# A change to a kernel

A Trainium2 kernel in Tile. Each change is traced through the code before it is run; then its result is given, and at the end why.

## The inputs

From the reference program:

~~~python
D_MODEL = 1024
BATCH = 1
SEQ = 1024
DEPTH = 2
N_A_LAYERS = DEPTH // 2
N_B_LAYERS = DEPTH - N_A_LAYERS
MLA_HEADS = 8
QK_NOPE = 128
QK_ROPE = 64
V_HEAD = 128
Q_LORA = 512
KV_LORA = 256
ROPE_THETA = 10000.0
DIFF_HEADS = 8
DIFF_HEAD = 64
DIFF_V = 2 * DIFF_HEAD
LAMBDA_STD = 0.1
D_FF = ((8 * D_MODEL // 3 + 255) // 256) * 256
EPS = 1e-6
Q_BLOCK = 128
NEG_INF = -1e30
kernel_name = "yoco_mla_diffattn_alibi_swiglu"
_drawn_inputs = setup_inputs
def setup_inputs(seed: int = 0) -> dict:
    key = jax.random.key(seed)
    ks = jax.random.split(key, 32)
    def w(k, shape, fan_in):
        return jax.random.normal(k, shape, jnp.float32) * (fan_in ** -0.5)
    def gain(k, shape):
        return 1.0 + 0.02 * jax.random.normal(k, shape, jnp.float32)
    nA, nB = N_A_LAYERS, N_B_LAYERS
    return {
        "x": jax.random.normal(ks[0], (BATCH, SEQ, D_MODEL), jnp.float32),
        "positions": jnp.broadcast_to(jnp.arange(SEQ, dtype=jnp.int32)[None, :], (BATCH, SEQ)),
        "attn_norm": gain(ks[1], (DEPTH, D_MODEL)),
        "ffn_norm": gain(ks[2], (DEPTH, D_MODEL)),
        "final_norm": gain(ks[3], (D_MODEL,)),
        "mla_w_dq": w(ks[4], (nA, D_MODEL, Q_LORA), D_MODEL),
        "mla_q_norm": gain(ks[5], (nA, Q_LORA)),
        "mla_w_uq": w(ks[6], (nA, Q_LORA, MLA_HEADS * (QK_NOPE + QK_ROPE)), Q_LORA),
        "mla_w_dkv": w(ks[7], (nA, D_MODEL, KV_LORA + QK_ROPE), D_MODEL),
        "mla_kv_norm": gain(ks[8], (nA, KV_LORA)),
        "mla_w_ukv": w(ks[9], (nA, KV_LORA, MLA_HEADS * (QK_NOPE + V_HEAD)), KV_LORA),
        "mla_w_o": w(ks[10], (nA, MLA_HEADS * V_HEAD, D_MODEL), MLA_HEADS * V_HEAD),
        "diff_kv_norm": gain(ks[11], (D_MODEL,)),
        "diff_w_k": w(ks[12], (D_MODEL, DIFF_HEADS * 2 * DIFF_HEAD), D_MODEL),
        "diff_w_v": w(ks[13], (D_MODEL, DIFF_HEADS * DIFF_V), D_MODEL),
        "diff_w_q": w(ks[14], (nB, D_MODEL, DIFF_HEADS * 2 * DIFF_HEAD), D_MODEL),
        "diff_lambda_q1": LAMBDA_STD * jax.random.normal(ks[15], (nB, DIFF_HEAD), jnp.float32),
        "diff_lambda_k1": LAMBDA_STD * jax.random.normal(ks[16], (nB, DIFF_HEAD), jnp.float32),
        "diff_lambda_q2": LAMBDA_STD * jax.random.normal(ks[17], (nB, DIFF_HEAD), jnp.float32),
        "diff_lambda_k2": LAMBDA_STD * jax.random.normal(ks[18], (nB, DIFF_HEAD), jnp.float32),
        "diff_subln": gain(ks[19], (nB, DIFF_V)),
        "diff_w_o": w(ks[20], (nB, DIFF_HEADS * DIFF_V, D_MODEL), DIFF_HEADS * DIFF_V),
        "ffn_w_gate_up": w(ks[21], (DEPTH, D_MODEL, 2 * D_FF), D_MODEL),
        "ffn_w_down": w(ks[22], (DEPTH, D_FF, D_MODEL), D_FF),
    }
def setup_inputs(seed=0):
    import zlib
    import numpy as np
    out = dict(_drawn_inputs(seed))
    spreads = {}
    factors = {'attn_norm': 4.331,
     'final_norm': 8.993,
     'mla_q_norm': 8.0,
     'mla_kv_norm': 8.0,
     'diff_kv_norm': 3.66,
     'diff_lambda_k2': 3.642,
     'diff_subln': 39.089,
     'ffn_norm': 8.0,
     'diff_lambda_q1': 3.07,
     'diff_lambda_k1': 4.261}
    for name, (base, spread) in spreads.items():
        noise = np.random.default_rng([zlib.crc32(name.encode()), seed]).standard_normal(out[name].shape)
        drawn = base * np.exp(spread * noise) if base else spread * noise
        out[name] = __import__('jax').numpy.asarray(drawn.astype(out[name].dtype))
    for name, factor in factors.items():
        out[name] = (out[name] * factor).astype(out[name].dtype)
    return out
~~~

## The kernel

This version passes the check below. Parts that the changes do not touch are left out, as marked.

~~~python
from contextlib import ExitStack
from itertools import chain
import numpy as np
import concourse.bass as bass
import concourse.tile as tile
from concourse import mybir
from concourse.masks import make_identity
from concourse._compat import with_exitstack
F32 = mybir.dt.float32
F32R = mybir.dt.float32r
I32 = mybir.dt.int32
AF = mybir.ActivationFunctionType
ALU = mybir.AluOpType
AX = mybir.AxisListType
PSUM = bass.MemoryType.PSUM
DRAM = bass.MemoryType.DRAM
P = 128
D = 1024
# ... lines 19 to 53 left out
        part = (rest // unit) * unit
        out.append(float(part))
        rest -= part
        grid -= 7
    return out
class Lazy:
    def __init__(self, tile_, ap):
        self.tile, self.ap = tile_, ap
    def __getitem__(self, key):
        return Lazy(self.tile, self.ap[key])
    @property
    def shape(self):
        return self.ap.shape
    def rearrange(self, *a, **k):
        return Lazy(self.tile, self.ap.rearrange(*a, **k))
    def bitcast(self, dtype):
        return Lazy(self.tile, self.ap.bitcast(dtype))
    def to_broadcast(self, shape):
        return Lazy(self.tile, self.ap.to_broadcast(shape))
    def unsqueeze(self, axis):
        return Lazy(self.tile, self.ap.unsqueeze(axis))
    def settle(self):
        t = self.tile
        if t.real is None:
            t.real = t.place.tile(t.shape, t.dtype, t.name)
        base = t.real if t.dtype == self.ap.dtype else t.real.bitcast(self.ap.dtype)
        return bass.AP(base.tensor, self.ap.offset, self.ap.ap)
class Held:
    def __init__(self, ring, kind, shape=None, dtype=None, name=None):
        self.ring, self.kind, self.shape, self.dtype, self.name = ring, kind, shape, dtype, name
        self.place, self.real, self.left, self.end = None, None, 0, 0.0
class Place:
    def __init__(self, pool, tag):
        self.pool, self.tag, self.last = pool, tag, None
    def tile(self, shape, dtype, name):
        self.last = self.pool.real.tile(shape, dtype, name=name, tag=self.tag, bufs=1)
        return self.last
class Pool:
    def __init__(self, plan, real, bufs, space):
        self.plan, self.real, self.bufs, self.space = plan, real, bufs, space
        self.places, self.turn, self.rings = {}, {}, {}
    def tile(self, shape, dtype, name, tag=None, bufs=None):
        if self.space == DRAM or tag is None:
            return self.real.tile(shape, dtype, name=name)
        places = self.tag(tag, bufs)
        if not self.plan.on:
            i = self.turn[tag] = (self.turn.get(tag, -1) + 1) % len(places)
            return places[i].tile(shape, dtype, name)
        made, ring = self.rings.get(tag, (None, None))
        if made is not self.plan.log:
            ring = Ring(self.plan, places)
            self.rings[tag] = self.plan.log, ring
        return self.plan.ask(ring, shape, dtype, name)
    def borrow(self, tag, places):
        self.tag(tag).extend(places)
    def tag(self, tag, bufs=None):
        if tag not in self.places:
            self.places[tag] = [Place(self, f"{tag}.{i}") for i in range(bufs or self.bufs)]
        return self.places[tag]
class Ring:
    def __init__(self, plan, places, most=None):
        self.n, self.most = len(places), most or {}
        self.waiting, self.held, self.places, self.psum = {}, {"before": 0}, [], places[0].pool.space == PSUM
        for p in places:
            plan.hold(self, p)
    def free_at(self, t):
        k = t.kind
        first = self.waiting[k][: len(self.places)]
        if t not in first or self.held[k] + first.index(t) >= self.most.get(k, 99):
            return None
        kept = sum(1 for q, w in self.waiting.items() if q != k and w and not self.held[q])
        if len(self.places) - first.index(t) <= (kept if self.n > 1 else 0):
            return None
        return min(at for at, _ in self.places)
    def take(self, t):
        i = min(range(len(self.places)), key=lambda i: self.places[i][0])
        t.place = self.places.pop(i)[1]
        self.waiting[t.kind].remove(t)
        self.held[t.kind] += 1
    def give(self, t):
# ... lines 134 to 140 stand in the diff
    SELF = {"tensor": 0.0, "vector": 0.13, "scalar": 0.15, "gpsimd": 0.15}
    def __init__(self, tc):
        self.tc, self.nc, self.on, self.rank, self.log, self.shapes = tc, tc.nc, False, 0, None, {}
        for e in self.ENGINES:
            setattr(self, e, _Engine(self, e))
    def start(self, dram):
        self.on, self.ops, self.log, self.direct, self.rank, self.stream, self.dram = True, [], {}, {}, 0, "main", dram
    def hold(self, ring, place):
        t = Held(ring, "before")
        if place.last is not None:
            t = self.direct.setdefault(place.last.tensor.name, t)
        else:
            self.direct[id(place)] = t
        t.ring, t.place = ring, place
        ring.held["before"] += 1
    def ask(self, ring, shape, dtype, name, kind=None):
        kind = kind or self.stream
        t = Held(ring, kind, shape, dtype, name)
        ring.waiting.setdefault(kind, []).append(t)
        ring.held.setdefault(kind, 0)
        key = (tuple(shape), dtype)
        if key not in self.shapes:
            self.shapes[key] = self.dram.real.tile(shape, dtype, name="shape")
        return Lazy(t, self.shapes[key])
    @staticmethod
    def region(ap, on_chip):
        size = mybir.dt.size(ap.dtype)
        dims = list(ap.ap)
        if not on_chip:
            return (0, 1, ap.offset * size, (ap.offset + sum((n - 1) * s for s, n in dims) + 1) * size)
        row = mybir.dt.size(ap.tensor.dtype)
        for n in ap.tensor.shape[1:]:
            row *= n
        p, f = divmod(ap.offset * size, row)
        return (p, p + dims[0][1], f, f + (sum((n - 1) * s for s, n in dims[1:]) + 1) * size)
    def record(self, engine, name, args, kw):
        op = Op()
        op.engine, op.n, op.rank = engine, len(self.ops), self.rank
        op.after, op.before, op.tiles, op.ready = set(), [], [], 0.0
        old = lambda a: a.settle() if isinstance(a, Lazy) and a.tile.real is not None else a
        args, kw = [old(a) for a in args], {k: old(a) for k, a in kw.items()}
        aps = [a for a in chain(args, kw.values()) if isinstance(a, (Lazy, bass.AP))]
        outs = [a for k, a in kw.items() if k in ("out", "accum_out")]
        if "out" not in kw:
            outs.insert(0, args[0])
        if name == "tensor_tensor_reduce":
            outs.append(args[-1])
        for a in aps:
            writes = any(a is o for o in outs)
            if isinstance(a, Lazy):
                t = key = a.tile
                r = self.region(a.ap, True)
            else:
                key = a.tensor.name
                r = self.region(a, a.space != DRAM)
                t = None if a.space == DRAM else self.direct.setdefault(key, Held(None, "before"))
            if t is not None and t not in op.tiles:
                op.tiles.append(t)
                t.left += 1
            keep = []
            for e in self.log.setdefault(key, []):
                q, w, other = e
                meet = q[0] < r[1] and r[0] < q[1] and q[2] < r[3] and r[2] < q[3]
                if meet and (w or writes) and other is not op:
                    op.after.add(other)
                if not (writes and r[0] <= q[0] and q[1] <= r[1] and r[2] <= q[2] and q[3] <= r[3] and other is not op):
                    keep.append(e)
            keep.append((r, writes, op))
            self.log[key] = keep
        shape = lambda a: a.ap if isinstance(a, Lazy) else a
        n = 1
        for s in outs[0].shape[1:]:
# ... lines 213 to 219 stand in the diff
        op.call = call
# ... lines 221 to 243 stand in the diff
        while len(order) < len(self.ops):
            best = None
# ... lines 246 to 252 stand in the diff
                            at = None if f is None or at is None else max(at, f)
                    if at is not None:
                        mine.append((at, op))
                if mine:
                    first = min(at for at, _ in mine)
                    at, op = min((c for c in mine if c[0] <= first + 1e-6), key=lambda c: (c[1].rank, c[1].n))
                    if best is None or at < best[0]:
                        best = at, op
# ... lines 261 to 267 stand in the diff
                t.left -= 1
                t.end = max(t.end, end + op.late)
                if t.left == 0 and t.ring is not None:
                    t.ring.give(t)
            for o in op.before:
                o.ready = max(o.ready, end + (op.late if o.engine != op.engine or op.engine == "sync" else self.SELF[op.engine]))
                left[o] -= 1
                if not left[o]:
                    ready[o.engine].append(o)
            order.append(op)
        self.on = False
        with self.tc.manual_schedule():
            for op in order:
                op.call()
class _Engine:
    def __init__(self, plan, name):
        self._plan, self._name = plan, name
    def __getattr__(self, name):
        plan, engine = self._plan, self._name
        if plan.on:
            return lambda *args, **kw: plan.record(engine, name, args, kw)
        put = lambda a: a.settle() if isinstance(a, Lazy) else a
        real = getattr(getattr(plan.nc, engine), name)
        return lambda *args, **kw: real(*map(put, args), **{k: put(a) for k, a in kw.items()})
@with_exitstack
def trunk(ctx: ExitStack, tc: tile.TileContext, A: dict):
    nc = Plan(tc)
    def pool(name, bufs=1, stack=ctx, **kw):
        return Pool(nc, stack.enter_context(tc.tile_pool(name=name, bufs=bufs, **kw)), bufs, kw.get("space"))
    const = pool("const")
    dram = pool("dram", space=DRAM)
    mm = pool("mm", 3, space=PSUM)
    ident = const.tile([P, P], F32, name="ident")
    make_identity(tc.nc, ident)
    ones = const.tile([P, 64], F32, name="ones")
    nc.vector.memset(ones, 1.0)
    gains = const.tile([P, N_GAIN], F32, name="gains")
    warm = const.tile([P, 1], F32, name="warm")
    nc.scalar.activation(warm, ones[:, 0:1], AF.Square)
    def gain(which, k):
        c = GAINS[which] + k
        return gains[:, c : c + 1]
    rt = dict(reuse_waits="tile")
    o_hi = dram.tile([HEADS, P, S], F32R, name="o_hi")
    o_lo = dram.tile([HEADS, P, S], F32R, name="o_lo")
    h_spill = dram.tile([2, KT, P, HF], F32, name="h_spill")
    h_mid = dram.tile([2, KT, P, HF], F32, name="h_mid")
    banks = [None, {}]
    def bank(name="ps"):
        if nc.on:
            return nc.ask(banks[0], [P, HF], F32, name, banks[1].get(name))
        return mm.tile([P, HF], F32, name=name, tag="mm")
    def f32(ap):
        return ap.bitcast(F32)
    def move(dst, src):
        nc.sync.dma_start(out=f32(dst), in_=f32(src))
    def split(dst_hi, dst_lo, src, scale=1.0, sub=None):
        nc.scalar.activation(dst_hi, src, AF.Copy, scale=scale)
        if isinstance(scale, float) and scale == 1.0:
            (sub or nc.vector).tensor_tensor(dst_lo, src, f32(dst_hi), ALU.subtract)
        else:
            nc.vector.scalar_tensor_tensor(dst_lo, src, scale, f32(dst_hi), ALU.mult, ALU.subtract)
    def mm3(ps, parts):
        n = len(parts)
        for i, (lh, ll, rh, rl) in enumerate(parts):
            nc.tensor.matmul(ps, lhsT=lh, rhs=rh, start=i == 0, stop=False)
            nc.tensor.matmul(ps, lhsT=lh, rhs=rl, start=False, stop=False)
            nc.tensor.matmul(ps, lhsT=ll, rhs=rh, start=False, stop=i == n - 1)
    small = pool("small", 2)
    def rsqrt(v, w):
        y, z, t = (small.tile([P, w], F32, name=n, tag=f"{n}{w}") for n in ("rsy", "rsz", "rst"))
        nc.vector.tensor_scalar(y.bitcast(I32), v.bitcast(I32), -0.5, 1597463007.0, ALU.mult, ALU.add)
        nc.vector.tensor_tensor(z, y, y, ALU.mult)
        nc.vector.tensor_tensor(z, z, v, ALU.mult)
        nc.vector.tensor_scalar(t, z, 0.375, -1.25, ALU.mult, ALU.add)
        nc.vector.tensor_tensor(t, t, z, ALU.mult)
        nc.vector.scalar_tensor_tensor(y, t, 1.875, y, ALU.add, ALU.mult)
        nc.vector.tensor_tensor(z, y, y, ALU.mult)
        nc.vector.tensor_tensor(z, z, v, ALU.mult)
        nc.vector.tensor_scalar(z, z, -0.5, 1.5, ALU.mult, ALU.add)
# ... lines 348 to 350 left out
    z1 = pool("z1", **rt)
    def in_xa(i, s):
        return s >= 2 or i == 0
    class Tags:
        def __init__(self, where, **names):
            self.where, self.names, self.turn = where, names, {}
        def tile(self, shape, dtype, name, tag, bufs=None):
            places = self.names[tag]
            i = self.turn[tag] = self.turn.get(tag, -1) + 1
            place = places[i % len(places)]
            return self.where(place).tile(shape, dtype, name=name, tag=place, **({"bufs": 1} if place[0] == "h" else {}))
# ... lines 362 to 367 left out
    class Norm:
# ... lines 369 to 371 left out
        def add(self, src, adder=None):
            if self.ss is None:
                self.ss = self.tmp.tile([P, HF], F32, name="ss", tag="ss", bufs=2)[:, : self.width]
                nc.scalar.activation(self.ss, src, AF.Square)
            else:
                sq = self.tmp.tile([P, HF], F32, name="sq", tag=self.tag)[:, : self.width]
                nc.scalar.activation(sq, src, AF.Square)
# ... lines 379 to 382 left out
        def invert(self):
# ... lines 384 to 389 left out
            if self.eps is None:
# ... lines 391 to 415 left out
    with tc.using_default_side("right"):
        late = pool("late", stack=l0)
    krh = late.tile([P, S], F32R, name="krh")
    krl = late.tile([P, S], F32R, name="krl")
    mask = late.tile([P, S], F32, name="mask")
# ... lines 421 to 429 left out
    mm2 = pool("mm2a", 3, stack=right, space=PSUM)
    mm2.borrow("mm2", mm.tag("mx", 1))
    spare = [f"x{i}{s}" for i in (5, 6) for s in (2, 3)]
    tmpa = Tags(lambda q: {"ss": norma, "r": norma, "craw": crawp, "t": norma}.get(q) or (wa_p if q[0] == "w" else early(q)), kraw=("z5",), ss=("ss",), r=("r",), craw=("craw",),
                t=("z6", "z7", "z8", "z9", "t", "t"), xh=[q + "h" for q in spare], xl=[q + "l" for q in spare],
                y=[f"wa{part}{k}" for k in range(4, 8) for part in "hl"], rot=[q + part for q in spare for part in "hl"])
    def trig_tables():
# ... lines 437 to 452 left out
        def less(dst, src, k, c):
            nc.vector.scalar_tensor_tensor(dst, k, -c, src, ALU.mult, ALU.add)
        def near(dst, src, c):
            nc.vector.tensor_scalar(dst, src, c, MAGIC, ALU.mult, ALU.add)
# ... lines 457 to 511 left out
            split(wh[:, a:b], wl[:, a:b], raw[:, a:b], sub=nc.vector if k < 2 else nc.gpsimd)
        wa_h.append(wh)
        wa_l.append(wl)
    def norm_bank(name):
        return mm2.tile([P, HF], F32, name=name, tag="norm", bufs=1)
    def compressed(f, acc, r):
        tok = slice(f * HF, (f + 1) * HF)
        kinds = (("q", Q_LORA, 0, NQ, cqh, cql), ("kv", KV_LORA, NQ, NC_, ckh, ckl))
        norms, raws = [], []
        for which, dim, lo_n, n_t, _, _ in kinds:
            norms.append(Norm(tmpa, dim, fast=f == 1, bank=bank if f else norm_bank))
            for n in range(lo_n, lo_n + n_t):
                c = tmpa.tile([P, HF], F32, name="craw", tag="craw", bufs=6)
                nc.vector.tensor_tensor(c, acc[n], r, ALU.mult)
                norms[-1].add(c)
                raws.append(c)
        kraw = tmpa.tile([P, HF], F32, name="kraw", tag="kraw")
        nc.vector.tensor_tensor(kraw, acc[NA - 1], r, ALU.mult)
        for norm in norms:
            yield
            norm.invert()
        for norm, (which, _, lo_n, n_t, dst_h, dst_l) in zip(norms, kinds):
            yield
            rr = norm.spread()
            for n in range(n_t):
                t = tmpa.tile([P, HF], F32, name="cn", tag="t")
                nc.vector.scalar_tensor_tensor(t, raws[lo_n + n], gain(which, n), rr, ALU.mult, ALU.mult)
                split(dst_h[n][f], dst_l[n][f], t)
        m1 = tmpa.tile([P, HF], F32, name="m1", tag="t")
        m2 = tmpa.tile([P, HF], F32, name="m2", tag="t")
        nc.vector.tensor_tensor(m1[0:64], kraw[0:64], cs[0:64, tok], ALU.mult)
        nc.vector.tensor_tensor(m2[0:64], kraw[64:128], cs[64:128, tok], ALU.mult)
        nc.vector.tensor_tensor(m1[0:64], m1[0:64], m2[0:64], ALU.add)
        split(krh[0:64, tok], krl[0:64, tok], m1[0:64])
        for t in (krh, krl):
            move(t[64:128, tok], t[0:64, tok])
        yield
    def rotary(g, f, ws):
        tok = slice(f * HF, (f + 1) * HF)
        px = []
        for wh, wl in ws:
            ps = mm2.tile([P, HF], F32, name="psr", tag="mm2")
            mm3(ps, [(wh[:, k * P : (k + 1) * P], wl[:, k * P : (k + 1) * P], cqh[k][f], cql[k][f]) for k in range(NQ)])
            px.append(ps)
        for i, (sgn, a, b) in enumerate(((ALU.subtract, c4, s4), (ALU.add, s4, c4))):
            t1 = tmpa.tile([P, HF], F32, name="t1", tag="rot")
            t2 = tmpa.tile([P, HF], F32, name="t2", tag="rot")
            nc.vector.tensor_tensor(t1, px[0], a[:, tok], ALU.mult)
            nc.vector.tensor_tensor(t2, px[1], b[:, tok], ALU.mult)
            nc.gpsimd.tensor_tensor(t1, t1, t2, sgn)
            yh = tmpa.tile([P, HF], F32R, name="yh", tag="y")
            yl = tmpa.tile([P, HF], F32R, name="yl", tag="y")
            split(yh, yl, t1)
            for part, y in ((i, yh), (2 + i, yl)):
                move(qr_d[part, 4 * g : 4 * g + 4, :, tok].rearrange("h f t -> (h f) t"), y)
    def rotary_weights(g):
        ws = []
        for i in range(2):
            raw = wa_p.tile([P, NQ * P], F32, name="wrr", tag="war", bufs=3)
            nc.sync.dma_start(out=raw, in_=A["wuqr"][2 * g + i])
            wh = wa_p.tile([P, NQ * P], F32R, name="wrh", tag=f"wah{2 * g + i}")
            wl = wa_p.tile([P, NQ * P], F32R, name="wrl", tag=f"wal{2 * g + i}")
            split(wh, wl, raw)
            ws.append((wh, wl))
        return ws
    TRIG = (0, 6)
    LEAD, INV, STEP = 4, (5, 6), {(1, 2), (1, 3), (1, 4), (1, 5), (1, 6)}
    before = iter(())
    w0 = Tags(early, raw=("z0", "z1"), hi=("z2", "z3"), lo=("z4", "z5"), khi=("z6", "z7"), klo=("z8", "z9"))
    def weight(src, width, k=""):
        raw = w0.tile([P, HF], F32, "wraw", "raw")[:, :width]
        nc.sync.dma_start(out=raw, in_=src)
        wh = w0.tile([P, HF], F32R, "whi", k + "hi")[:, :width]
        wl = w0.tile([P, HF], F32R, "wlo", k + "lo")[:, :width]
        split(wh, wl, raw, sub=nc.gpsimd)
        return wh, wl
    heads = {}
    def project_early():
        st = heads[0] = {}
        st["wq"] = weight(A["wuqn"][0], NQ * P)
        st["wk"] = weight(A["wuk"][0], NC_ * P, "k")
        for nm, f in EARLY:
            ps = st[nm, f] = bank("psp")
            mm3(ps, projection(nm, f, st))
    EARLY = (("k", 0), ("q", 0), ("k", 1))
    def projection(nm, f, st):
        wh, wl = st["w" + nm]
        srch, srcl, n = (cqh, cql, NQ) if nm == "q" else (ckh, ckl, NC_)
        return [(wh[:, k * P : (k + 1) * P], wl[:, k * P : (k + 1) * P], srch[k][f], srcl[k][f]) for k in range(n)]
    for f in range(2):
        acc = [mm2.tile([P, HF], F32, name="acc", tag="mm2") for _ in range(4)] + [bank() for _ in range(3)]
        norm = Norm(tmpa, D, adder=nc.gpsimd if f else nc.vector, bank=norm_bank)
        after = []
        for k in range(KT):
            if (f, k) == TRIG:
                c4, s4, cs = trig_tables()
                causal_mask()
            if (f, k) in STEP:
                next(before, None)
            x = xt[k]
            xh = tmpa.tile([P, HF], F32R, name="xh", tag="xh")
            xl = tmpa.tile([P, HF], F32R, name="xl", tag="xl")
            split(xh, xl, x, scale=gain("attn0", k))
            for i in range(0 if k == 0 else k + LEAD, min(k + LEAD + 1, KT)):
                norm.add(xt[i])
            if k == INV[f]:
                norm.invert()
                r = norm.spread()
            if f == 0:
                after.append(load_x(1, k))
            for n in range(NA):
                cols = slice(n * P, (n + 1) * P)
                nc.tensor.matmul(acc[n], lhsT=wa_h[k][:, cols], rhs=xh, start=k == 0, stop=False)
                nc.tensor.matmul(acc[n], lhsT=wa_h[k][:, cols], rhs=xl, start=False, stop=False)
                nc.tensor.matmul(acc[n], lhsT=wa_l[k][:, cols], rhs=xh, start=False, stop=k == KT - 1)
        for _ in before:
            pass
        xt = after
        before = compressed(f, acc, r)
        next(before)
    ws = [rotary_weights(g) for g in range(2)]
    rotary(0, 0, ws[0])
    next(before), next(before)
    rotary(1, 0, ws[1])
    next(before)
    for _ in before:
        pass
    for g in range(2):
        rotary(g, 1, ws[g])
    project_early()
    nc.finish()
    right.close()
    def score_chunks(w):
        off = 128 if w == 640 else 0
        out, a = [], 0
        while a < w:
            b = min(w, a + HF - (off + a) % HF)
            out.append((a, b, off))
            a = b
        return out
    PAIRW = 2 * P
    qk = pool("qk0", 2, stack=l0, **rt)
    vp = pool("v0", 16, stack=l0, **rt)
    att = pool("att0", 2, stack=l0, **rt)
    scp = pool("sc0", 2, stack=l0, space=PSUM, **rt)
    class Transposed:
        def __init__(self, pool_):
            self.pool, self.hi, self.lo = pool_, {}, {}
        def take(self, p, qt):
            qs = slice((qt % 2) * P, (qt % 2 + 1) * P)
            for g in range(0, qt + 1, 4):
                n = min(4, qt + 1 - g)
                if g not in self.hi:
                    self.hi[g] = self.pool.tile([P, 4, PAIRW], F32R, name="pth", tag="pth", bufs=3)
                    self.lo[g] = self.pool.tile([P, 4, PAIRW], F32R, name="ptl", tag="ptl", bufs=3)
                tp = bank("tp").rearrange("p (k c) -> p k c", k=4)
                for i in range(n):
                    nc.tensor.transpose(tp[:, i, :], p[:, (g + i) * P : (g + i + 1) * P], ident)
                split(self.hi[g][:, :n, qs], self.lo[g][:, :n, qs], tp[:, :n, :])
        def values(self, ps, vh, vl, c):
            last = 2 * c + 1
            for kt in range(last + 1):
                qs = slice(P, PAIRW) if kt == last else slice(0, PAIRW)
                ph = self.hi[kt // 4 * 4][:, kt % 4, qs]
                pl = self.lo[kt // 4 * 4][:, kt % 4, qs]
                nc.tensor.matmul(ps[:, qs], lhsT=vh[kt], rhs=ph, start=kt == 0, stop=False)
# ... lines 678 to 684 left out
    def project0(h):
# ... lines 686 to 697 left out
        def proj(nm, f):
            tok = slice(f * HF, (f + 1) * HF)
            ps = st.get((nm, f))
            if ps is None:
# ... lines 702 to 723 left out
    def scores0(h, qt):
# ... lines 725 to 727 left out
        ps = scp.tile([P, S], F32, name="sc", tag="sc")
# ... lines 729 to 741 left out
        nc.scalar.activation(p[:, :w], sc, AF.Exp, bias=nmax[:, 0:1], scale=-1.0, accum_out=tot)
# ... lines 743 to 747 left out
        ps = bank("pso")[:, :PAIRW]
# ... lines 749 to 760 left out
    def out_weight(layer, n, raw=None, pair=None):
        ws = []
        for i in range(2):
            src = A[f"wo{layer}"][n, :, i * HF : (i + 1) * HF]
            if pair is not None:
                t, w = raw(src), pair()
            else:
                t = out_w.tile([P, HF], F32, "wr", "raw")
                nc.sync.dma_start(out=t, in_=src)
# ... lines 770 to 817 left out
    def attention(layer, project, scores, out, order, att, resid):
# ... lines 819 to 827 left out
        def run(*tasks, due=10**6):
            nc.rank, rank = due + 1e-6 * len(nc.ops), nc.rank
# ... lines 830 to 832 left out
            nc.rank, nc.stream = rank, "main"
        def attend(h, qts):
            trs = {}
            for qt in qts:
                nc.rank += 1
# ... lines 838 to 845 left out
        for h in range(HEADS):
            todo = project(h) if h else first
            rest += todo.get("late", ())
            tasks = [*todo["qka"], *todo["qkb"]] + ([*todo["v0"], *todo["v1"]] if h % 2 == 0 else [])
            n_qk = len(todo["qka"]) + len(todo["qkb"])
            for i, t in enumerate(tasks):
                if h or i >= FIRST[layer]:
                    run(t, due=nc.rank - (QK_DUE[layer] if i < n_qk else V_DUE[layer]))
# ... lines 854 to 857 left out
        run(*rest, due=nc.rank - LATE)
# ... lines 859 to 869 left out
    GROUPS = ((0, 1), (2, 3, 4), (5, 6, 7), (8, 9, 10))
    SLOTS = (0, 1, 2, 3, 0, 1, 2, 3, 0, 1, 2)
    def block_tail(layer, half, resid, last, side_work=None, ahead=None, meanwhile=None):
# ... lines 873 to 877 left out
        mm2 = pool(f"mmf{layer}", stack=body, space=PSUM, **rt)
# ... lines 879 to 889 left out
        def dtile(i, s):
            return xtile(*DOWN.get((i, s), (i, s)))
        def wtile():
            return [wp.tile([P, HF], F32R, name="w" + part, tag="w" + part, bufs=8) for part in "hl"]
        def raw(src=None, np_=4):
            t = wp.tile([P, HF], F32, name="wr", tag="wr", bufs=8)
            if src is not None:
                nc.sync.dma_start(out=t[:, : np_ * P], in_=src)
# ... lines 898 to 921 left out
        for n, ps in zip(range(KT - 2, KT), half.banks):
# ... lines 923 to 944 left out
        class Columns:
# ... lines 946 to 948 left out
            def block(self, i):
                if self.b[i] is None:
# ... lines 951 to 969 left out
            def get(self, i):
                while self.forms[i] is None:
                    j = next(self.order)
                    src = self.form(j)
                    w = self.np * P
                    hi, lo = (t[:, :w] for t in (self.kept[j]() if j in self.kept else wtile()))
                    split(hi, lo, src[:, :w])
                    self.forms[j] = hi, lo
                return self.forms[i]
        def product(ps, i, cols, xs, start=True):
            wh, wl = cols.get(i)
# ... lines 981 to 987 left out
        extra = {1: (("z2", "z3"), ("z4", "z5"), ("z6", "z7")), 5: (("h20", "h21"), ("h30", "h31"), ("z8", "z9")), 6: (("z10", "z11"), ("z12", "z13"), ("h60", "h70"))}
        quarters = {}
        def quarter_operands(i, src, eng):
            more = [[(hp if q[0] == "h" else zpool(q)).tile([P, HF], F32R, name=f"x{part}", tag=q) for q, part in zip(pair, "hl")] for pair in extra[i]]
            for k in range(2):
                f0, f2 = src(k), src(k + 2)
# ... lines 994 to 1001 left out
            view = lambda tiles, c: [[t[:, c] for t in pair] for pair in tiles]
            s2, s3, s4 = ([[t[:, c] for t in pair] for c in (L, R)] for pair in more)
            quarters[i] = [view(x[i][:2], L), view(x[i][2:], L), s4, view(x[i][2:], R), view(x[i][:2], R), s2, s3]
        def quarter_products(i, w0, w1, d0, d1):
# ... lines 1006 to 1011 left out
            for s in (w0, t13, t24, w1):
                w = wtile()
                c = R if s is w1 else slice(0, HF)
# ... lines 1015 to 1044 left out
        def up(p):
# ... lines 1046 to 1048 left out
            a, c, s1, s2, s5, sg, late = ([None, None] for _ in range(7))
            def step(m, i):
# ... lines 1051 to 1070 left out
                if i == 4:
# ... lines 1072 to 1075 left out
                    late[m] = [cols[m].form(i) for i in (5, 6)]
# ... lines 1077 to 1089 left out
            quarter_products(5, late[0][0], late[1][0], *s2)
# ... lines 1091 to 1094 left out
            quarter_products(6, late[0][1], late[1][1], *sg)
# ... lines 1096 to 1137 left out
        def down_last(g, xs):
            norms = [Norm(tags, D, fast=True, bank=acc_c)]
            kept = []
            for n in range(4):
# ... lines 1142 to 1162 left out
                cols.get(6)
            banks = {}
            def second(n, i, c):
                if i == 4:
                    banks[n] = acc_a() if n % 2 or meanwhile is not None else bank("pb")
# ... lines 1168 to 1172 left out
            parts = [slice(0, HF)] if meanwhile is not None else [L, R]
            steps = [(0, 4), (1, 4), (2, 4), (0, 6), (1, 6), (3, 4), (2, 6), (3, 6)]
            first, norm = iter(()), norms[0]
            later = 0 if meanwhile is not None else 1
            for c in parts:
                before, norm = norm, Norm(tags, D, fast=True, bank=acc_c, width=c.stop - c.start)
                second(*steps[0], c), second(*steps[1], c)
                before.invert()
# ... lines 1181 to 1184 left out
                r = before.spread()
                first = chain(first, last(0, h[0], r, raw) if before is norms[0] else last(1, h[1], r, raw, L))
                for s in steps[3:]:
                    second(*s, c)
                    done(*s, c, norm, nc.gpsimd if s != steps[-1] else None)
                    nc.rank += later
                    next(first, None)
                    nc.rank -= later
            fill = meanwhile() if meanwhile is not None else iter(())
# ... lines 1194 to 1199 left out
            nc.rank += later
            for _ in chain(first, fill):
                pass
            nc.rank -= later
# ... lines 1204 to 1225 left out
        def prepare(xs, free, pairs):
            for p in free:
# ... lines 1228 to 1258 left out
        for i, src in ((5, h[0][4:]), (6, h[1][4:])):
            for k in range(4):
                x[i][k] = xtile(i, k)
                c = L if k < 2 else slice(0, HF)
                split(*(t[:, c] for t in x[i][k]), src[k][:, c], sub=nc.vector if i == 5 else nc.gpsimd)
            quarter_operands(i, src.__getitem__, nc.vector if i == 5 else nc.gpsimd)
        def whole(k):
            t = zpool("z0").tile([P, HF], F32, name="whole", tag=f"z{k // 2}")
            nc.gpsimd.tensor_tensor(t, *map(f32, x[1][k]), ALU.add)
            return t
        CUT = 2 if side_work is None else 4
        xs = [[] for _ in range(7)]
        for p in range(NJ // 2):
            if p == 2 and side_work is not None:
# ... lines 1273 to 1289 left out
        for g in range(len(GROUPS) - 1):
            after = [[] for _ in range(7)]
            taken = [SLOTS[p] for p in GROUPS[g]]
            free = [p for p in GROUPS[g + 1] if SLOTS[p] not in taken]
            more = [p for p in GROUPS[g + 1] if p not in free]
            side = prepare(after, free, more)
            for n in range(4):
                i = 0
                for _ in down(g, n, xs):
                    next(side, None)
                    if n == 3:
                        for p in more:
                            place(after, p, i)
                    i += 1
            xs = after
        if ahead is not None:
# ... lines 1306 to 1313 left out
    def positions_and_lambda(z):
        def parts(t, w, dst):
            for d, dt, at in ((dst[0], mybir.dt.int16, 1), (dst[1], mybir.dt.uint16, 0)):
                nc.vector.tensor_copy(d, t.bitcast(dt).rearrange("p (w two) -> p w two", two=2)[:, :, at])
# ... lines 1318 to 1352 left out
    def weight1(src, which, k0, n, width):
# ... lines 1354 to 1357 left out
        for i in range(2):
            raw = z1.tile([P, HF], F32, name="wr", tag=f"z{i}")
            nc.sync.dma_start(out=raw, in_=src[:, i * HF : (i + 1) * HF])
# ... lines 1361 to 1390 left out
        waiting = []
# ... lines 1392 to 1411 left out
    scp = pool("sc1", 2, stack=l1, space=PSUM, **rt)
    heads.clear()
    def project1(h):
# ... lines 1415 to 1469 left out
        late = []
        v1 = [lambda k=k: vproj(k) for k in range(4, 8)]
        if h == HEADS - 2:
            late, v1 = [vprep, *v1], []
        if h == 0:
            qka, qkb = [pk, pq, lambda: both_use(0)], [lambda: both_use(1)]
        elif h == HEADS - 1:
            qka, qkb = [pk, pq, k0, q0], []
            late = [lambda: prep("k", True), k1, lambda: prep("q", True), q1]
        else:
            qka, qkb = [pk, k0, k1], [pq] + ([q0, q1] if order1(h)[0] == 0 else [q1, q0])
        return {
# ... lines 1482 to 1485 left out
            "late": late,
        }
    def scores1(h, qt):
# ... lines 1489 to 1497 left out
        for j in range(2):
# ... lines 1499 to 1509 left out
            nc.scalar.activation(p[:, :w], sc, AF.Exp, bias=nmax[:, 0:1], scale=-1.0, accum_out=tot)
# ... lines 1511 to 1520 left out
        ps = bank("pso")[:, :PAIRW]
# ... lines 1522 to 1559 left out
def _columns(w, n):
    k, cols = w.shape
# ... lines 1562 to 1598 left out
def kernel(**inputs):
# ... lines 1600 to 1603 left out
    A = {n: nc.dram_tensor(n, a.shape, mybir.dt.from_np(a.dtype), kind="ExternalInput").ap() for n, a in arrays.items()}
    A["out"] = nc.dram_tensor("out", (2, KT, P, HF), F32, kind="ExternalOutput").ap()
# ... lines 1606 to 1610 left out
~~~

## The check

Each version is built for the chip and then run in the instruction-level simulator with its race detector on. The run must end, and the outputs must be finite and agree with the reference within bounds. A version can fail by a data race, a semaphore race, a deadlock, NaN or inf, wrong values, a read of memory that it has not written, or a refusal by the build. The simulator fills memory that was never written with NaN and refuses most reads of bytes that still belong to an earlier tile. Tile gives a tile its slot at its first write; tiles of one tag take their slots in the order in which the code first writes them, while other ready work may be reordered; a deadlock over slots is found when the kernel is built. The race detector takes semaphore waits and drains, with what follows from them, as order. Queue order serves between TensorE's matmuls and transposes, except in the row-tile case below; on another engine it does not order a compute instruction's write after an earlier compute instruction's read, whatever the distance. It also counts as data races, when nothing orders them, two engines on one PSUM bank and 32-partition quadrant, reads included; two matmuls from different row tiles of one tiling mode into one bank and quadrant; and two Pool instructions in which different Q7 cores both read or both write the same 16 partitions, the cores being counted from each operand's start partition. A wait on an engine's compute instruction covers its earlier compute instructions. Most reads of SBUF or PSUM bytes last written under another tensor's name are refused, padding included.

## Change 1, to the kernel above

~~~diff
--- before.py
+++ after.py
@@ -134,7 +134,7 @@
         self.places.append((t.end, t.place))
         self.held[t.kind] -= 1
 class Op:
-    __slots__ = ("engine", "call", "us", "late", "after", "before", "ready", "rank", "tiles", "n")
+    __slots__ = ("engine", "call", "us", "late", "after", "before", "ready", "rank", "tiles", "n", "port", "at")
 class Plan:
     ENGINES = ("tensor", "vector", "scalar", "gpsimd", "sync")
     HOP = 0.5
@@ -213,7 +213,14 @@
             n *= s
         src = next((a for a in chain(args[1:], [kw[k] for k in ("in_", "lhsT") if k in kw]) if isinstance(a, (Lazy, bass.AP))), outs[0])
         psum = src.tile.ring.psum if isinstance(src, Lazy) else src.space == PSUM
-        op.us, op.late = self.cost(engine, name, n, shape(src).dtype, psum, "accum_out" in kw, 4 * n * outs[0].shape[0])
+        ins = [a for a in aps if not any(a is o for o in outs)]
+        wide = [a for a in ins if a.shape[-1] > 1 or len(a.shape) > 2]
+        on_sbuf = [a for a in wide if (not a.tile.ring.psum if isinstance(a, Lazy) else a.space not in (PSUM, DRAM))]
+        out_sbuf = not outs[0].tile.ring.psum if isinstance(outs[0], Lazy) else outs[0].space != PSUM
+        op.port = engine == "gpsimd" or engine == "vector" and (
+            len(on_sbuf) > 1 or out_sbuf and len(on_sbuf) == len(wide) and name in ("tensor_scalar", "tensor_copy", "memset"))
+        short = engine == "sync" and any(d.ap[-1][0] != 1 for d in map(shape, aps) if d.space == DRAM)
+        op.us, op.late = self.cost(engine, name, n, shape(src).dtype, psum, len(ins) - len(wide), "accum_out" in kw, 4 * n * outs[0].shape[0], short)
         def call():
             put = lambda a: a.settle() if isinstance(a, Lazy) else a
             return getattr(getattr(self.nc, engine), name)(*map(put, args), **{k: put(a) for k, a in kw.items()})
@@ -221,23 +228,28 @@
         for o in op.after:
             o.before.append(op)
         self.ops.append(op)
-    def cost(self, engine, name, n, dtype, psum, accum, size):
+    def cost(self, engine, name, n, dtype, psum, scalars, accum, size, short):
         if engine == "tensor":
             if name == "transpose":
-                return 0.107, self.HOP
-            return n * (1 if dtype == F32R else 6 if n <= 64 else 8) / 2400, self.HOP
+                return 0.109, self.HOP
+            if dtype == F32R:
+                return max(0.108, (n + 32) / 2400), self.HOP
+            return 2 * max(0.11, (2 * n + 32) / 2400), self.HOP
         if engine == "scalar":
-            return (0.05 if psum else 0.09) + n / 1200 + 0.19 * accum, self.HOP
+            return (0.165 if psum else 0.2) + n / 1200 + 0.09 * min(1, scalars) + 0.19 * accum, self.HOP
         if engine == "vector":
-            return 0.067 + n / 960 + 0.063 * (name == "scalar_tensor_tensor" and not psum), self.HOP
+            if name in ("tensor_scalar", "tensor_copy", "memset") and not psum:
+                n /= 2
+            return 0.14 + n / 960 + 0.06 * min(1, scalars) + 0.16 * (name == "tensor_tensor_reduce"), self.HOP
         if engine == "gpsimd":
-            return (0.245 + n / 1200 if name == "tensor_scalar" else 0.15 + n / 475), self.HOP
-        return max(0.45, size / 360e3), 2.2
+            return (0.26 + n / 1200 if name != "tensor_tensor" else 0.17 + n / 460), self.HOP
+        return max(0.45, size / 360e3), 8.0 if short else 3.0
     def finish(self):
         for t in self.direct.values():
             if t.ring is not None and t.left == 0:
                 t.ring.give(t)
         free = {e: 0.0 for e in self.ENGINES}
+        port = 0.0
         left = {op: len(op.after) for op in self.ops}
         ready = {e: [op for op in self.ops if op.engine == e and not left[op]] for e in self.ENGINES}
         order = []
@@ -246,7 +258,7 @@
             for e in self.ENGINES:
                 mine = []
                 for op in ready[e]:
-                    at = max(op.ready, free[e])
+                    at = max(op.ready, free[e], port if op.port else 0.0)
                     for t in op.tiles:
                         if t.place is None and t.ring is not None:
                             f = t.ring.free_at(t)
@@ -261,7 +273,10 @@
             assert best is not None, "the plan is stuck"
             at, op = best
             ready[op.engine].remove(op)
+            op.at = at
             end = free[op.engine] = at + op.us
+            if op.port:
+                port = end
             for t in op.tiles:
                 if t.place is None and t.ring is not None:
                     t.ring.take(t)
~~~

### Trace

1. The diff in order.
 - Hunk 1: `Op.__slots__` gains `port` and `at`.
 - Hunk 2: `record` computes `ins`, `wide`, `on_sbuf`, `out_sbuf`, `op.port` and `short`, and passes two kinds of new data to `cost`. No buffer is touched.
 - Hunk 3: `cost` gets a new signature and new microsecond values. `finish` gets a `port` clock.
 - Hunk 4: the candidate time becomes `max(op.ready, free[e], port if op.port else 0.0)`.
 - Hunk 5: `op.at = at` is stored, and `port = end` is set after an op that holds the port.
 - No tile, tag, bank, shape, operand or semaphore is altered. What can change is the order in which `finish` emits the recorded calls.

2. Slots. With `__slots__`, an attribute outside the tuple raises an error. The new assignments are `op.port = ...` in `record` and `op.at = at` in `finish`, and both names are in the tuple. `op.port` is set before `self.ops.append(op)`, so every op read by `finish` has it. `op.at` is written and not read in the printed lines.

3. Call against signature. The call passes engine, name, n, dtype, psum, `len(ins) - len(wide)`, the accum flag, size and short. The definition is `cost(self, engine, name, n, dtype, psum, scalars, accum, size, short)`. That is nine against nine in the same order. Each branch returns a pair, which unpacks into `op.us, op.late`.

4. Attributes of `Lazy`. `Lazy` has no `space`. `on_sbuf` and `out_sbuf` ask `a.tile.ring.psum` for a `Lazy` and `a.space` only otherwise. Can `a.tile.ring` be None? `Held(None, "before")` is built only for non-Lazy keys. A `Lazy` comes from `ask`, which does `Held(ring, ...)`, and `Ring.__init__` sets `psum`. The `shape` property covers `a.shape[-1]`, and `Lazy.rearrange` keeps the type. This closes.

5. The `short` expression. `map(shape, aps)` turns a `Lazy` into `a.ap`, a view of the stand-in made by `self.dram.real.tile(shape, dtype, name="shape")`. Does that break anything? The stand-in lives in DRAM, so an on-chip `Lazy` also passes `d.space == DRAM` and has its last step tested. A `[P, HF]` view has last step 1, so nothing happens. A strided one would be costed at 8.0 instead of 3.0 microseconds, a planning number only. `d.ap[-1][0]` reads a [step, count] pair in the same form that `region` unpacks with `for s, n in dims`. The `rearrange("h f t -> (h f) t")` destination of `rotary` keeps a last step of 1 too.

6. Ops with few operands. For a `memset(ones, 1.0)`-like call, `aps` has one entry, which is an output. `ins`, `wide` and `on_sbuf` are empty, and `len(on_sbuf) == len(wide)` is 0 == 0. With an SBUF output `op.port` is True, with no index error. In `tensor_tensor(m1[0:64], m1[0:64], m2[0:64], ...)` the two `m1[0:64]` are distinct objects, so `ins` has two. In `tensor_tensor(z, z, v, ...)` the same object is excluded by `is`, leaving one. That miscounts the port use, but only for the estimate. Dependencies come from the untouched loop `for a in aps`, where the same object is recorded as a write and so conflicts with earlier reads and writes alike.

7. A per-partition scalar: `split(xh, xl, x, scale=gain("attn0", k))` gives ins `x` [128, 512] and `gains[:, c:c+1]` [128, 1]. `wide` holds one, so scalars = 1, and the cost is 0.2 + 512/1200 + 0.09 = 0.717 against 0.517 before. It is finite and positive. For matmul, n = 512 gives max(0.108, 544/2400) = 0.227. All durations are positive, so the clocks advance.

8. Is every emitted order still a legal order of the data? An op enters `ready` only when `left[o]` reaches 0, meaning each op in `op.after` has been appended to `order`. `op.after` is filled where `meet and (w or writes)`. Neither rule uses the cost. For trip 1 all ops with `left` 0 compete. For a middle trip, an `xh` split must precede the matmuls that read it. For the last trip, `len(order) == len(self.ops)` ends the loop. Different costs pick a different topological order, and Tile derives the waits from the instructions as they are then called.

9. Slot reuse. `ring.take(t)` pops a place at the first scheduled op of a tile, and `ring.give(t)` returns it only when `t.left == 0`, after the last accessor has been picked. So the emitted order always has every accessor of the old tile before `place.tile(...)` of the new one, at `bufs=1` per place. That holds for any cost. A stale-name read or a slot cycle inside Tile would need that bracket broken, and it is not.

10. Can the plan stick at `assert best is not None`? The new `port` term only raises `at` to a finite number; it never makes it None. None comes only from `free_at`, which looks at queue position, `held`, `most` and `kept`, not at times. Which ring is taken first does depend on time, so a different order could in principle strand two kinds. Within one kind, `first.index(t)` and the `kept` reservation hold places back: with 3 places, one other waiting kind holding none, and index 2, the value 3 - 2 = 1 <= 1 returns None. So the other waiting kind keeps a place. Crossings between rings cannot be enumerated, because the `nc.start` sites and the `most` values are left out. This stays a small risk.

11. PSUM groups. Could the reorder let one group's `start` clear another's bits? The Trainium skill's PSUM page states that a first matmul clears `has_written` over the whole 2 KiB bank on the quadrants written, so two interleaved groups in disjoint columns of one bank would lose a partial sum. `region` compares byte ranges, so disjoint halves get no edge.
 - In `values`, the matmuls use columns 0:256 and finally 128:256, which overlap. They form a chain.
 - In `mm3`, all three matmuls write the same `ps`, also a chain.
 - In `down_last`, `second` asks for a new `banks[n]` at `i == 4` for each part, so L and R get separate tiles.
 - In `Transposed.take`, the transposes write disjoint `tp[:, i, :]` and accumulate nothing.
 - The bodies of `quarter_products` and `product` are left out. So their bank layout cannot be checked.

12. Engine conflicts on a bank. A new order may put a scalar read near a tensor write in the same bank under another column range. Tile serialises same-bank pairs of two engines within a tensor, and two live tiles never share a bank. The reorder goes through the same tracking, so no pair loses its wait. Pool operations reach only SBUF as before, since no op changes engine.

13. DMA order. `move(t[64:128, tok], t[0:64, tok])` reads what `split` wrote. The log keys both on the tile with partitions 0:64, which meet, so the edge stands. The new 3.0 or 8.0 latency shifts later readers only in the plan's estimate. An underestimated completion costs time, not correctness, since the wait is generated from the access. Numbers are unaffected too, because chains in one bank stay ordered by overlap and so sums keep their order.

14. Weighing. The change touches only a cost model and a tie between ready ops. New names exist, arities match, and the attribute accesses are guarded. The riskiest new access is `d.space` and `d.ap[-1][0]` on stand-in tiles, closed by `region`, which already unpacks the same `ap` pairs, and by `a.space != DRAM` on ordinary access patterns. Remaining doubts are a stuck plan across rings and half-bank groups in unseen bodies. Neither follows from a printed line. The forecast is a pass.

Verdict before the run: it passes the check (chance of passing: 85 in 100).

### Result

The version deadlocked.

~~~text
DeadlockException: Deadlock detected!
Tile psp_1247 (needed by I-1248, InstMatmult from kernel.py::226) is waiting for a slot of tag 'mm.1' of pool 'mm' (bufs=1); all of that tag's slots are held by psp_1115.
Tile wraw_1412 (needed by I-1413, InstDMACopy from kernel.py::226) is waiting for a slot of tag 'z0.0' of pool 'z1' (bufs=1); all of that tag's slots are held by wraw_1344.
If the tiles on a line above must be live at the same time, raise bufs= for their tag or give some of them another tag.
  line 1621, in kernel: with tile.TileContext(nc) as tc:
~~~

## Trying a fix

The first line says that psp_1247, written by the planned matmul I-1248, needs `mm.1` while psp_1115 still holds it. `project_early` asks for three `psp` banks and keeps them in `heads[0]`; `proj` fetches them with `st.get((nm, f))` after `nc.finish()`. Inside this plan `left` counts only their matmuls, so `give` returns a finished bank, and `take` picks the place with the smallest `t.end`. The new `cost` values and port clock likely let one early projection end before a norm bank, so a later projection takes that place. The earlier result's reader is emitted after that write, and likely depends on work held behind it: a cycle. The second line, wraw_1412 behind wraw_1344 on `z0.0`, is likely its consequence. A repair can keep these banks held to the plan's end, whatever the costs; the asking line knows which outlive it.

~~~diff
--- before.py
+++ after.py
@@ -608,4 +608,5 @@
         for nm, f in EARLY:
             ps = st[nm, f] = bank("psp")
+            ps.tile.left += 1
             mm3(ps, projection(nm, f, st))
     EARLY = (("k", 0), ("q", 0), ("k", 1))
~~~

The extra count keeps `left` above zero, so no place of a `psp` bank returns during this plan, and three projections get three different places of the three. They are the last banks asked for; `free_at` admits a waiter only while a place remains for each earlier one of its kind, so norm banks should still be served. The next plan counts their readers through `place.last`. A left-out kind map or another bank kept across plans could still stick; a pass is likelier. Chance of passing: 75 in 100.

The patched version passed the check.

The run confirms that holding the `psp` banks to the plan's end removes both waits; it does not show which times moved psp_1247 onto the place, and the patched version was not run on a chip. The patch cures the fault and keeps all of change 1, giving up only reuse of those places within the plan. That the ring has just three places, which kinds it serves, and that the next plan builds a ring over the same places all rest on lines left out.

## Why change 1 failed

The rule is in the code: `record` raises `left` only for ops recorded in the current plan, so a tile that a later plan reads counts as finished at its last recorded use. Each place is a tag with `bufs=1`, and Tile keeps such a slot until all of the tile's accessors are done, whichever plan they came from. The kernel before the change had the same early give and was likely protected only by the order its costs produced.

On a chip. The build stops while the instructions are being ordered, so no program exists and nothing reaches a chip.

The trace in hindsight. Step 9 went wrong: "the emitted order always has every accessor of the old tile before `place.tile(...)` of the new one ... That holds for any cost." It assumed that all accessors are recorded in the plan. `project_early()` directly before `nc.finish()`, and `st.get((nm, f))` in `project0`, show banks kept for use after the plan. No step visited `project_early`.

Step 8 does not reach the fault: `op.after` orders only recorded ops, so a legal order inside the plan says nothing of slots needed after it. Step 10 looked for a stuck plan, but the plan ended and Tile found the cycle in what it emitted.

Step 14's "a tie between ready ops" is also false: costs set `op.ready`, `free`, and the `t.end` by which `take` picks a place. So step 1's "No tile, tag, bank, shape, operand or semaphore is altered" is false too: a place is a tag, and new costs can give a planned tile another tag and bank. Step 13's "costs time, not correctness" holds for the data waits only, since the estimates also decide the slots. The arity and cost counts in steps 3 and 7 recount correctly.

To carry over. When a change re-times a planner that recycles slots after the last recorded use, list the tiles that outlive the plan and check that something keeps their slots; a safe order that came only from the old costs is no protection.
